# A change to a kernel

A Trainium2 kernel in raw Bass. Each change is traced through the code before it is run; then its result is given, and at the end why.

## The inputs

From the reference program:

~~~python
D_MODEL = 1024
BATCH = 1
SEQ = 128
DEPTH = 2
DEC_BATCH = 1
DEC_SEQ = 512
PAST_LEN = 128
GRID_W = 64
HEAD_DIM = 64
N_HEADS = 8
N_KV_HEADS = 2
ATTN_WIDTH = N_HEADS * HEAD_DIM
KV_WIDTH = N_KV_HEADS * HEAD_DIM
POOL_WIDTH = D_MODEL - ATTN_WIDTH
POOL_WINDOWS = (2, 4, 8, 16)
N_POOL_GROUPS = 4
POOL_GROUP_DIM = POOL_WIDTH // N_POOL_GROUPS
IN_WIDTH = ATTN_WIDTH + 2 * KV_WIDTH + POOL_WIDTH
D_FF = 2816
CONV_WIDTH = 3
Q_BLOCK = 128
ROPE_THETA = 10000.0
EPS = 1e-6
N_MOD = 6
kernel_name = 'hybrid_attn_pool_diffusion_trunk'
_drawn_inputs = setup_inputs
def setup_inputs(seed: int = 0) -> dict:
    key = jax.random.key(seed)
    ks = jax.random.split(key, 24)
    nrm = jax.random.normal
    f32 = jnp.float32
    d = D_MODEL
    return {
        'x_prompt': nrm(ks[0], (BATCH, SEQ, d), f32),
        'x_sample': nrm(ks[1], (DEC_BATCH, DEC_SEQ, d), f32),
        'cache_k': nrm(ks[2], (DEC_BATCH, DEPTH, PAST_LEN, N_KV_HEADS, HEAD_DIM), f32),
        'cache_v': nrm(ks[3], (DEC_BATCH, DEPTH, PAST_LEN, N_KV_HEADS, HEAD_DIM), f32),
        'c': nrm(ks[4], (DEC_BATCH, d), f32),
        'c_ctx': nrm(ks[5], (d,), f32),
        'w_mod': nrm(ks[6], (DEPTH, d, N_MOD * d), f32) * (0.5 * d ** -0.5),
        'b_mod': nrm(ks[7], (DEPTH, N_MOD * d), f32) * 0.01,
        'norm1_g': 1.0 + 0.05 * nrm(ks[8], (DEPTH, d), f32),
        'w_in': nrm(ks[9], (DEPTH, d, IN_WIDTH), f32) * d ** -0.5,
        'q_norm_g': 1.0 + 0.05 * nrm(ks[10], (DEPTH, HEAD_DIM), f32),
        'k_norm_g': 1.0 + 0.05 * nrm(ks[11], (DEPTH, HEAD_DIM), f32),
        'w_pool': nrm(ks[12], (DEPTH, N_POOL_GROUPS, POOL_GROUP_DIM, POOL_GROUP_DIM), f32) * POOL_GROUP_DIM ** -0.5,
        'pool_scale': 1.0 + 0.05 * nrm(ks[13], (DEPTH, POOL_WIDTH), f32),
        'w_out': nrm(ks[14], (DEPTH, d, d), f32) * d ** -0.5,
        'norm2_g': 1.0 + 0.05 * nrm(ks[15], (DEPTH, d), f32),
        'w_up': nrm(ks[16], (DEPTH, d, 2 * D_FF), f32) * d ** -0.5,
        'conv_w': nrm(ks[17], (DEPTH, CONV_WIDTH, 2 * D_FF), f32) * CONV_WIDTH ** -0.5,
        'conv_b': nrm(ks[18], (DEPTH, 2 * D_FF), f32) * 0.01,
        'w_down': nrm(ks[19], (DEPTH, D_FF, d), f32) * D_FF ** -0.5,
        'final_norm_g': 1.0 + 0.05 * nrm(ks[20], (d,), f32),
    }
def setup_inputs(seed=0):
    import zlib
    import numpy as np
    out = dict(_drawn_inputs(seed))
    spreads = {}
    factors = {'cache_k': 8.0,
     'cache_v': 6.665,
     'b_mod': 3.696,
     'q_norm_g': 8.0,
     'pool_scale': 3.926,
     'conv_b': 8.0}
    for name, (base, spread) in spreads.items():
        noise = np.random.default_rng([zlib.crc32(name.encode()), seed]).standard_normal(out[name].shape)
        drawn = base * np.exp(spread * noise) if base else spread * noise
        out[name] = __import__('jax').numpy.asarray(drawn.astype(out[name].dtype))
    for name, factor in factors.items():
        out[name] = (out[name] * factor).astype(out[name].dtype)
    return out
~~~

## The kernel

This version passes the check below. Parts that the changes do not touch are left out, as marked.

~~~python
from contextlib import ExitStack
import numpy as np
import concourse.bass as bass
from concourse import mybir
F32 = mybir.dt.float32
F32R = mybir.dt.float32r
ALU = mybir.AluOpType
ACT = mybir.ActivationFunctionType
AX_X = mybir.AxisListType.X
P = 128
HALF = P // 2
QUAD = 32
# ... lines 13 to 19 left out
def shape_constants(n_prompt, n_sample, head_dim):
    ident = np.eye(P, dtype=np.float32)
# ... lines 22 to 37 left out
    fold = np.tile(np.eye(QUAD), (P // QUAD, P // QUAD))
# ... lines 39 to 41 left out
def build(nc, x_prompt, x_sample, cache_k, cache_v, c, c_ctx, w_mod, b_mod, norm1_g, w_in,
          q_norm_g, k_norm_g, w_pool, pool_scale, w_out, norm2_g, w_up, conv_w, conv_b,
          w_down, final_norm_g, consts, y_prompt, y_sample, new_k, new_v):
    DEPTH, D, IN_WIDTH = w_in.shape
# ... lines 46 to 55 left out
    NK = D // P
# ... lines 57 to 61 left out
    N_MOD = 6
# ... lines 63 to 88 left out
        at = 0 if b == 1 else NH // 2
# ... lines 90 to 96 left out
    GROUP_END = {end: i for i, (end, _, _) in enumerate(GROUPS)}
    with ExitStack() as ctx:
        def sb(name, shape, dt=F32, at=ctx):
            return at.enter_context(nc.sbuf_tensor(name, shape, dt))
        def sem(name):
            return ctx.enter_context(nc.semaphore(name))
# ... lines 103 to 106 left out
        mod_raw = sb("mod_raw", [P, 2, D])
        mod_acc = sb("mod_acc", [P, 2, D])
        mod_part = sb("mod_part", [P, 2, D // QUAD])
        n_const = consts.shape[1]
        cst = sb("cst", [P, n_const])
        ident, head_ones, ones = (cst[:, i * P:(i + 1) * P] for i in range(3))
        cos, sin = (cst[:, 3 * P + i * TS:3 * P + (i + 1) * TS] for i in range(2))
        fold = cst[:, n_const - P:n_const]
        edge = cst[:, 3 * P + 2 * TS:n_const - P].rearrange("p (g s e c) -> p g s e c", g=NPOOL, s=2, e=2)
        vec = sb("vec", [P, DEPTH, 3, P])
        mod = sb("mod", [P, DEPTH, N_MOD, 2, NK])
        gain = sb("gain", [P, DEPTH, 2, 2, NK])
# ... lines 119 to 125 left out
        ssum = sb("ssum", [P, T])
        v_feat = sb("v_feat", [P, T])
        prob = [sq[:, 0, :], sq[:, 1, :], v_feat[:, :]]
        small = sb("small", [P, 3, 4])
# ... lines 130 to 137 stand in the diff
        XE_SCALAR, XE_VECTOR = [4, 6], [0, 1, 2, 3, 5, 7]
        with ExitStack() as inputs:
            in_hi = sb("in_hi", [P, NK, T], F32R, at=inputs)
            in_lo = sb("in_lo", [P, NK, T], F32R, at=inputs)
            with ExitStack() as own:
# ... lines 143 to 150 stand in the diff
            with ExitStack() as own:
                qk = sb("qk", [P, 3, T], at=own)
                k_rstd = sb("k_rstd", [P, T], at=own)
                keys = sb("keys", [P, T + PAST], at=own)
                q_st = sb("q_st", [P, NH, T], F32R, at=own)
                k_hi = sb("k_hi", [P, KV // HD, T + PAST], F32R, at=own)
                k_lo = sb("k_lo", [P, KV // HD, T + PAST], F32R, at=own)
                rope = sb("rope", [P, 2, TS], at=own)
                prob_t = sb("prob_t", [P, 2, T], at=own)
# ... lines 160 to 162 left out
                U_W = U_S + TS + PAD
                u = sb("u", [P, NPOOL, U_W], at=own)
                tree = sb("tree", [P, 2, U_W], at=own)
            prob_place = [prob_t[:, 0, :], prob_t[:, 1, :], tree[:, 0, 0:T], tree[:, 1, 0:T]]
            with ExitStack() as own:
                conv = sb("conv", [P, 2, T], at=own)
                act_hi = sb("act_hi", [P, FG, T], F32R, at=own)
                act_lo = sb("act_lo", [P, FG, T], F32R, at=own)
                silu_a = sb("silu_a", [P, T], at=own)
                w_own_up = [act_lo[:, :, :].rearrange("p g t -> p (g t)")[:, T + i * NK * P:T + (i + 1) * NK * P]
                            .rearrange("p (k n) -> p k n", k=NK) for i in range(6)]
        with ExitStack() as own:
            yout = sb("yout", [P, NT, D], at=own)
            yf = sb("yf", [P, 2, T], at=own)
        pair = [ctx.enter_context(nc.psum_tensor(f"pair{i}", [P, 2 * 512], F32)) for i in range(4)]
# ... lines 178 to 180 left out
        V_BMOD, V_CONVB, V_N1, V_N2, V_PS, V_QG, V_KG = (0, 0), (0, 48), (0, 92), (0, 100), (0, 108), (0, 112), (0, 113)
# ... lines 182 to 185 left out
        def v(L, place, i, n=1):
            return vec[:, L, place[0], ds(place[1] + i, n)]
        s_const, s_rows, s_x = sem("const_loaded"), sem("rows_loaded"), [sem(f"x_loaded{b}") for b in range(5)]
        s_crow = sem("cond_rows_loaded")
        s_vec_t, s_vec = sem("vec_transposed"), sem("vec_ready")
        s_cond, s_eps = sem("cond_ready"), sem("eps_ready")
# ... lines 192 to 198 stand in the diff
        s_lin, s_free = sem("lin_done"), sem("lin_free")
        s_gain, s_mfirst = sem("gain_ready"), sem("first_used")
        s_xsq = sem("x_squares_summed")
        s_mraw = [sem(f"mod_loaded{i}") for i in range(2)]
        s_macc, s_mred, s_mod = sem("mod_accumulated"), sem("mod_reduced"), sem("mod_ready")
# ... lines 204 to 224 left out
        s_first, s_const0 = [sem(f"first_loaded{i}") for i in range(8)], sem("ident_loaded")
# ... lines 226 to 241 left out
        def o_place(G):
            _, b, pairs = GROUPS[G]
            at = ((G // 2 + (1 if b == 0 else 0)) % 2) * 512
            src = pair[3][:, at:at + len(pairs) * P].rearrange("p (t c) -> p t c", t=len(pairs))
# ... lines 246 to 277 left out
        def _(sp):
            def load_w(n, s, src, nk):
                if not isinstance(n, int) or n >= 2:
                    sp.wait_ge(s_wlo, n - 1)
                sp.dma_start(w_raw[:, s, 0:nk, :], src).then_inc(s_raw[s], 16)
            def load_mod(C, k, s):
                if C is None:
                    return
                if not isinstance(k, int) or unit(C, k) >= 2:
# ... lines 287 to 303 stand in the diff
            def load_in(L, n):
                load_w(tile_in(L) + n, n % 2, w_in_v[L][:, :, IN_COLUMN[n]:IN_COLUMN[n] + P], NK)
            def load_out(L, m):
                load_w(tile_out(L) + m, m % 2, w_out_v[L][:, :, m * P:(m + 1) * P], NK)
            for i, src in enumerate((c_ctx, c.rearrange("a d -> (a d)"))):
                sp.dma_start(cond_rows[i * NK:(i + 1) * NK, :], src.rearrange("(r c) -> r c", c=P)).then_inc(s_crow, 16)
            sp.dma_start(ident, consts[:, 0:P]).then_inc(s_const0, 16)
            sp.dma_start(fold, consts[:, n_const - P:n_const]).then_inc(s_const0, 16)
# ... lines 312 to 321 stand in the diff
            load_second(0)
            load_second(1)
            for L in range(DEPTH):
                if L > 0:
                    sp.wait_ge(s_o, L * NU)
                sp.dma_start(past[:, 0, :], cache_k[0, L].rearrange("t h d -> t (h d)")).then_inc(s_past, 16)
                sp.dma_start(past[:, 1, :], cache_v[0, L].rearrange("t h d -> t (h d)")).then_inc(s_past, 16)
                sp.dma_start(wp[:, :, :], w_pool[L].rearrange("g c d -> c g d")).then_inc(s_wp, 16)
                for n in range(N_IN):
                    if n + 4 < N_IN:
                        load_in(L, n + 4)
# ... lines 333 to 336 left out
                if L == 0:
                    sp.wait_ge(s_second, NK)
# ... lines 339 to 357 left out
                for g in range(NG):
                    A, B, C = mlp_chunks(L, g)
# ... lines 360 to 387 left out
                    elif L + 1 < DEPTH:
                        for n in range(4):
                            load_in(L + 1, n)
            for i, b in enumerate(Y_VECTOR):
                sp.wait_ge(s_yn, i + 1)
                dst = y_prompt[0] if b == 0 else y_sample[0, (b - 1) * P:b * P, :]
                sp.dma_start(dst, yout[:, b, :]).then_inc(s_out, 16)
            sp.wait_ge(s_out, 16 * (NT + 2 * DEPTH))
        @block.gpsimd
        def _(pool):
# ... lines 398 to 405 left out
            def add_squares(i, m):
# ... lines 407 to 411 left out
                pool.tensor_tensor(ssum[:, :], ssum[:, :], sq_slot(m), ALU.add).then_inc(s_ss, 1)
            def sq_slot(m):
                return sq[:, m % 2, :]
            def add_halves(i):
                pool.wait_ge(s_ss, adds(i - 1) + NK - 2)
                pool.wait_ge(s_sqa, 2 * i - 1)
                pool.tensor_tensor(ssum[:, A_LO:A_HI], ssum[:, A_LO:A_HI], sq[:, 0, A_LO:A_HI], ALU.add).then_inc(s_ssa, 1)
                for m in range(NK - 2, NK if i % 2 == 1 else NK - 1):
                    pool.wait_ge(s_ss, adds(i - 1) + m)
                    pool.wait_ge(s_sq, (i - 1) * NK + m + 1)
                    pool.tensor_tensor(ssum[:, 0:EDGE], ssum[:, 0:EDGE], sq[:, m % 2, 0:EDGE], ALU.add).then_inc(s_ss, 1)
            pool.memset(cond_cols, 0.0).then_inc(s_c32z, 1)
            for L in range(DEPTH):
# ... lines 425 to 431 stand in the diff
                for at in (0, U_P + TP, U_S + TS):
                    pool.memset(u[:, :, at:at + PAD], 0.0).then_inc(s_upad, 1)
                done = L * sum(range(1, NPOOL + 1))
# ... lines 435 to 437 left out
                for g in range(NPOOL):
                    pool.wait_ge(s_u, 2 * (L * NPOOL + g + 1))
                    src, lo, hi = u[:, g, :], 0, U_W
                    for r in range(g + 1):
                        left, right = (1, 0) if r == 0 else (2 ** (r - 1), 2 ** (r - 1))
                        lo, hi = lo + left, hi - right
# ... lines 444 to 448 left out
                        pool.tensor_tensor(dst[:, lo:hi], src[:, lo - left:hi - left], src[:, lo + right:hi + right],
                                           ALU.add).then_inc(s_tstep, 1)
                        done += 1
                        src = dst
                    pool.wait_ge(s_tstep, done)
                    for s, (at, n) in enumerate(((U_P, TP), (U_S, TS))):
                        for e_, a0 in enumerate((at, at + n - PAD)):
                            pool.tensor_tensor(src[:, a0:a0 + PAD], src[:, a0:a0 + PAD], edge[:, g, s, e_, :],
                                               ALU.mult).then_inc(s_tree, 1)
                for e in range(NE):
# ... lines 459 to 463 left out
                    pool.tensor_tensor(rope[:, 1, :], rope[:, 0, :], sin, ALU.mult).then_inc(s_rp, 1)
                    pool.tensor_tensor(tgt, tgt, cos, ALU.mult).then_inc(s_rp, 1)
                    pool.wait_ge(s_rp, 2 * E + 2)
                    pool.tensor_tensor(tgt, tgt, rope[:, 1, :], ALU.add).then_inc(s_qk, 1)
# ... lines 468 to 471 left out
                for g in range(NG):
                    def gate(j, L=L, g=g):
# ... lines 474 to 476 left out
                        pool.tensor_tensor(silu_a[:, :], silu_a[:, :], conv[:, 1, :], ALU.mult).then_inc(s_act, 1)
# ... lines 478 to 489 left out
        def _(act_e):
            def hi(n, s, nk):
# ... lines 492 to 494 left out
                act_e.activation(w_hi[:, s, 0:nk, :], w_raw[:, s, 0:nk, :], ACT.Copy).then_inc(s_whi, 1)
            def slot_loads(n, s):
                return n // 2 + 1 if isinstance(n, int) else (n - s) // 2 + 1
            def hi_own(n):
                s = n % 2
                act_e.wait_ge(s_raw[s], 16 * slot_loads(n, s))
                act_e.activation(own_place(n)[0], w_raw[:, s, 0:NK, :], ACT.Copy).then_inc(s_whi, 1)
            def hi_at(base, i, s, nk):
                act_e.wait_ge(s_raw[s], 16 * (i + (base // 2 + 1)))
                act_e.wait_ge(s_lin, 2 * i + (base + s - 1))
                act_e.activation(w_hi[:, s, 0:nk, :], w_raw[:, s, 0:nk, :], ACT.Copy).then_inc(s_whi, 1)
# ... lines 506 to 520 left out
            def std_a(i):
                act_e.wait_ge(s_stata, i)
                act_e.activation(rtok[:, A_TILES[0]:NT], pair[3][:, A_TILES[0]:NT], ACT.Sqrt, bias=eps[:, 0:1],
                                 scale=1.0 / D).then_inc(s_sda, 1)
            def std_b(i):
                act_e.wait_ge(s_stat, i)
                act_e.activation(rtok[:, 0:A_TILES[0]], pair[3][:, 0:A_TILES[0]], ACT.Sqrt, bias=eps[:, 0:1],
                                 scale=1.0 / D).then_inc(s_sd, 1)
            def norm(i, L, which, n, upd, early, after):
# ... lines 530 to 536 left out
                act_e.wait_ge(s_mod, L * N_MOD + 3 * which + 1)
                for k in range(NK):
                    for ci, a, b in SEG_A:
                        act_e.wait_ge(s_nta, (i - 1) * NK + k + 1)
                        act_e.activation(in_hi[:, k, a:b], norm_t[:, k % 2, a:b], ACT.Identity,
                                         bias=mod[:, L, 3 * which, ci, k:k + 1]).then_inc(s_hhia, 1)
# ... lines 543 to 552 left out
                for k in range(NK):
                    for ci, a, b in SEG_B:
                        act_e.wait_ge(s_nt, 2 * (i * NK + k) + 1 + ci)
                        act_e.activation(in_hi[:, k, a:b], norm_t[:, k % 2, a:b], ACT.Identity,
                                         bias=mod[:, L, 3 * which, ci, k:k + 1]).then_inc(s_hhi, 1)
                if early:
                    act_e.wait_ge(s_raw[1], 16 * slot_loads(n + 5, 1))
                    act_e.wait_ge(s_lin, n + 2)
                    act_e.activation(w_hi[:, 1, 0:NK, :], w_raw[:, 1, 0:NK, :], ACT.Copy).then_inc(s_whi, 1)
            for src, at, n, t in ((b_mod, 0, 48, 0), (conv_b, 48, 44, 0), (norm1_g, 92, NK, 0), (norm2_g, 100, NK, 0),
                                  (pool_scale, 108, NPOOL, 0)):
                act_e.dma_start(rows[at:at + n, :, t, :], src.rearrange("l (r c) -> r l c", c=P)).then_inc(s_rows, 16)
            act_e.wait_ge(s_vec_t, 1)
            act_e.wait_ge(s_c32z, 1)
            act_e.activation(cond_cols[:, :, 0:2], pair[2][0:P, 0:2 * NK].rearrange("p (c k) -> p k c", c=2),
                             ACT.Silu).then_inc(s_c32, 1)
            act_e.activation(cond[:, :, :].rearrange("p a b -> p (a b)"), pair[2][0:P, 0:2 * NK], ACT.Silu).then_inc(s_cond, 1)
            for src, at in ((q_norm_g, 112), (k_norm_g, 113)):
                for i in range(2):
                    act_e.dma_start(rows[at:at + 1, :, 0, i * HD:(i + 1) * HD],
                                    src.rearrange("l (r c) -> r l c", r=1)).then_inc(s_rows, 16)
# ... lines 574 to 584 left out
            for k in XE_SCALAR:
                act_e.wait_ge(s_xt, k + 1)
                act_e.activation(x[:, k, :], pair[k % 2][:, 0:T], ACT.Copy).then_inc(s_xe, 1)
            act_e.wait_ge(s_eps, 2)
            act_e.wait_ge(s_xsq, NT)
            act_e.activation(rtok[:, :], rtok[:, :], ACT.Sqrt, bias=eps[:, 0:1], scale=1.0 / D).then_inc(s_sd, 1)
            for L in range(DEPTH):
                act_e.wait_ge(s_vec_t, L + 2)
                for t in range(3):
                    ins = act_e.activation(vec[:, L, t, 0:N_ROWS[t]], pair[L][:, t * P:t * P + N_ROWS[t]], ACT.Copy)
                ins.then_inc(s_vec, 1)
# ... lines 596 to 605 stand in the diff
                    act_e.wait_ge(s_h, 2 * (k - 1))
                for ci, a, b in SEG:
                    act_e.activation(sq[:, k % 2, a:b], xhat[:, k, a:b], ACT.Identity,
                                     scale=gain[:, 0, 0, ci, k:k + 1],
                                     bias=mod[:, 0, 0, ci, k:k + 1]).then_inc(s_nt, 1)
                act_e.wait_ge(s_nt, 2 * (k + 1))
                act_e.activation(in_hi[:, k, :], sq[:, k % 2, :], ACT.Copy).then_inc(s_hhi, 2)
            for L in range(DEPTH):
# ... lines 614 to 622 left out
                def q_hi(e, heads=(0, 1)):
                    act_e.wait_ge(s_qk, L * NE + e + 1)
                    for i in heads:
                        a = i * HALF
                        act_e.activation(q_st[a:a + HALF, 2 * (e - 1) + i, :], qk[a:a + HALF, e % 3, :],
                                         ACT.Copy).then_inc(s_qs_hi, 1)
                for n in range(N_IN):
                    N = tile_in(L) + n
                    if L == 0 and n == NK + 1:
                        act_e.wait_ge(s_second, NK)
                        act_e.activation(second_rows, pair[3][:, 512:1024], ACT.Copy).then_inc(s_srow, 1)
                    act_e.wait_ge(s_lin, N + 1)
                    e = e_of(n)
                    if e is not None:
# ... lines 637 to 639 left out
                        elif L > 0:
# ... lines 641 to 646 left out
                        if e == 0:
                            act_e.activation(qk[:, 0, :], lin[n % 2], ACT.Copy).then_inc(s_free, 1)
                        else:
                            act_e.activation(qk[:, e % 3, :], lin[n % 2], ACT.Copy, scale=v(L, V_QG, 0)).then_inc(s_free, 1)
                    elif n == IN_V:
                        act_e.activation(v_feat[:, :], lin[n % 2], ACT.Copy).then_inc(s_free, 1)
# ... lines 653 to 656 left out
                    if n == IN_Q + 1:
# ... lines 658 to 661 left out
                        act_e.activation(val[:, :, :], pair[2][:, 0:T].rearrange("p (t c) -> p t c", t=NT),
                                         ACT.Copy).then_inc(s_val, 1)
                        act_e.activation(keys[:, TP:TP + PAST], pair[2][:, T:T + P], ACT.Copy).then_inc(s_pk, 1)
# ... lines 665 to 668 left out
                        for g in range(KV // HD):
                            for a in (g * HALF, (1 - g) * HALF):
                                act_e.activation(k_hi[a:a + HALF, g, :], keys[g * HALF:(g + 1) * HALF, :],
                                                 ACT.Copy).then_inc(s_ks_hi, 1)
                    if n == IN_Q + 2:
                        act_e.wait_ge(s_kt, L + 1)
                        act_e.activation(k_out[:, :], pair[2][:, T:T + P], ACT.Copy).then_inc(s_kout, 1)
# ... lines 676 to 687 left out
                for i in range(NU + 4):
# ... lines 689 to 701 left out
                    if 2 <= i < NU + 2:
# ... lines 703 to 707 left out
                        act_e.activation(prob_place[j % 4][:, 0:nkeys], pair[2][:, 0:nkeys], ACT.Copy).then_inc(s_pte, 1)
                    if i - 4 in GROUP_END:
                        src, dst = o_place(GROUP_END[i - 4])
                        act_e.wait_ge(s_o, L * NU + i - 3)
                        act_e.activation(in_hi[dst], src, ACT.Copy).then_inc(s_ohi, 1)
# ... lines 713 to 768 left out
            def gained(m, a, b, upto, sem_):
                act_e.wait_ge(s_yt, upto)
                act_e.activation(yf[:, m % 2, a:b], x[:, m, a:b], ACT.Copy, scale=v(0, V_FIN, m)).then_inc(sem_, 1)
# ... lines 772 to 796 left out
        def _(dve):
# ... lines 798 to 801 left out
            def o_low(L, G):
                src, dst = o_place(G)
                dve.wait_ge(s_ohi, L * NO + G + 1)
                dve.tensor_tensor(in_lo[dst], src, in_hi[dst].bitcast(F32), ALU.subtract).then_inc(s_olo, 1)
            def lo(n, s, nk):
                dve.wait_ge(s_whi, n + 1)
                if isinstance(n, int) and n in OWN:
                    hi_, lo_ = own_place(n)
                    dve.tensor_tensor(lo_, w_raw[:, s, 0:nk, :], hi_.bitcast(F32), ALU.subtract).then_inc(s_wlo, 1)
                    return
                dve.tensor_tensor(w_lo[:, s, 0:nk, :], w_raw[:, s, 0:nk, :], w_hi[:, s, 0:nk, :].bitcast(F32),
                                  ALU.subtract).then_inc(s_wlo, 1)
# ... lines 814 to 818 left out
            def mod_unit_at(C, k, s, half, first, conds=(0, 1)):
# ... lines 820 to 824 left out
                for ci in conds:
                    if first:
                        dve.tensor_scalar(mod_acc[:, ci, :], mod_raw[:, s, :], cond[:, ci, 0:1], None,
                                          ALU.mult).then_inc(s_macc, 1)
                    else:
                        dve.wait_ge(s_macc, 2 * k + (2 * unit(C, 0) + ci - 1))
                        dve.scalar_tensor_tensor(out=mod_acc[:, ci, :], in0=mod_raw[:, s, :],
                                                 scalar=cond[:, ci, ds(k, 1)], in1=mod_acc[:, ci, :],
                                                 op0=ALU.mult, op1=ALU.add).then_inc(s_macc, 1)
# ... lines 834 to 842 left out
            def mod_finish(C):
                if C is None:
                    return
                L, ch = C // N_MOD, C % N_MOD
# ... lines 847 to 862 left out
                ins.then_inc(s_mod, 1)
                if ch % 3 == 1:
                    dve.wait_ge(s_mod, C + 1)
# ... lines 866 to 869 left out
                    ins.then_inc(s_gain, 1)
            def norm(i, L, which, n, res, C, early, after):
                def scaled(k, half):
                    for ci, a, b in SEG_A if half == 0 else SEG_B:
# ... lines 874 to 878 left out
                        dve.scalar_tensor_tensor(out=norm_t[:, k % 2, a:b], in0=x[:, k, a:b],
                                                 scalar=gain[:, L, which, ci, k:k + 1], in1=lin[3][:, a:b],
                                                 op0=ALU.mult, op1=ALU.mult).then_inc(s_nta if half == 0 else s_nt, 1)
                def low(k, half):
                    for ci, a, b in SEG_A if half == 0 else SEG_B:
# ... lines 884 to 887 left out
                        dve.scalar_tensor_tensor(out=in_lo[:, k, a:b], in0=norm_t[:, k % 2, a:b],
                                                 scalar=mod[:, L, 3 * which, ci, k:k + 1],
                                                 in1=in_hi[:, k, a:b].bitcast(F32),
                                                 op0=ALU.add, op1=ALU.subtract).then_inc(s_ha if half == 0 else s_h, 1)
# ... lines 892 to 900 left out
                dve.wait_ge(s_gain, 2 * L + which + 1)
# ... lines 902 to 930 left out
            def residual_a(i, s, L, ch, m):
                dve.wait_ge(s_lina, 2 * (i - 1) + s + 1)
                for ci, a, b in SEG_A:
                    ins = dve.scalar_tensor_tensor(out=x[:, m, a:b], in0=lin[s][:, a:b],
                                                   scalar=mod[:, L, ch, ci, m:m + 1], in1=x[:, m, a:b],
                                                   op0=ALU.mult, op1=ALU.add)
                ins.then_inc(s_xa, 1)
            def residual_b(N, s, L, ch, m):
                dve.wait_ge(s_lin, N + 1)
                for ci, a, b in SEG_B:
                    ins = dve.scalar_tensor_tensor(out=x[:, m, a:b], in0=lin[s][:, a:b],
                                                   scalar=mod[:, L, ch, ci, m:m + 1], in1=x[:, m, a:b],
                                                   op0=ALU.mult, op1=ALU.add)
                ins.then_inc(s_xupd, 1)
            def residual(N, s, L, ch, m):
                dve.wait_ge(s_lin, N + 1)
                for ci, a, b in SEG:
                    ins = dve.scalar_tensor_tensor(out=x[:, m, a:b], in0=lin[s][:, a:b],
                                                   scalar=mod[:, L, ch, ci, m:m + 1], in1=x[:, m, a:b],
                                                   op0=ALU.mult, op1=ALU.add)
# ... lines 951 to 958 left out
            for k in range(NK):
# ... lines 960 to 962 left out
                    dve.wait_ge(s_xe_dve, XE_VECTOR.index(k) + 1)
                dve.tensor_tensor(xhat[:, k, :], x[:, k, :], lin[3], ALU.mult).then_inc(s_xhat, 1)
            dve.wait_ge(s_vec, 1)
# ... lines 966 to 981 stand in the diff
                def k_norm():
                    dve.wait_ge(s_qsd, 2 * L + 1)
                    dve.reciprocal(k_rstd[:, :], k_rstd[:, :]).then_inc(s_qrs, 1)
                    dve.wait_ge(s_qrs, 2 * L + 1)
                    dve.wait_ge(s_free, L * (N_IN - NPOOL) + 1)
                    for d, a, b in ((keys[:, 0:TP], 0, TP), (keys[:, TP + PAST:], TP, T)):
                        ins = dve.scalar_tensor_tensor(out=d, in0=qk[:, 0, a:b], scalar=v(L, V_KG, 0),
                                                       in1=k_rstd[:, a:b], op0=ALU.mult, op1=ALU.mult)
                    ins.then_inc(s_kn, 1)
                    dve.wait_ge(s_kn, L + 1)
                def q_recip():
# ... lines 993 to 995 left out
                    dve.tensor_scalar(rq[:, 1, :], rq[:, 0, :], -1.0, None, ALU.mult).then_inc(s_nrq, 1)
# ... lines 997 to 1011 left out
                def window_end(g):
                    dve.wait_ge(s_tree, 4 * (L * NPOOL + g + 1))
                    for at, n in ((U_P, TP), (U_S, TS)):
                        ins = dve.scalar_tensor_tensor(out=u[:, g, at:at + n], in0=tree[:, g % 2, at:at + n],
                                                       scalar=1.0 / WINDOWS[g], in1=u[:, g, at:at + n],
                                                       op0=ALU.mult, op1=ALU.subtract)
# ... lines 1018 to 1023 left out
                for n in range(N_IN):
                    N = tile_in(L) + n
                    dve.wait_ge(s_lin, N + 1)
                    if n < NPOOL:
                        if n == 0:
                            dve.wait_ge(s_upad, 3 * (L + 1))
                        src = lin[2 if n == 2 else n % 2]
                        dve.tensor_copy(u[:, n, U_P:U_P + TP], src[:, 0:TP]).then_inc(s_u, 1)
                        dve.tensor_copy(u[:, n, U_S:U_S + TS], src[:, TP:T]).then_inc(s_u, 1)
# ... lines 1033 to 1040 left out
                    if n == IN_Q + 1:
                        for g in range(KV // HD):
                            for i, a in enumerate((g * HALF, (1 - g) * HALF)):
                                dve.wait_ge(s_ks_hi, (L * 2 + g) * 2 + 1)
                                own = slice(g * HALF, (g + 1) * HALF)
# ... lines 1046 to 1058 left out
                for i in range(NU + 1):
                    if i < NU:
# ... lines 1061 to 1063 left out
                        dve.tensor_reduce(small[:, i % 3, 3:4], lin[i % 2][:, 0:nkeys], AX_X, ALU.max).then_inc(s_max, 1)
# ... lines 1065 to 1071 left out
                    if i > 0:
# ... lines 1073 to 1077 left out
                        dve.tensor_scalar(prob[j][:, 0:nkeys], prob[j][:, 0:nkeys],
                                          small[:, j, 2:3], None, ALU.mult).then_inc(s_prob, 1)
# ... lines 1080 to 1086 left out
                for m in range(N_OUT - 2):
                    N = tile_out(L) + m
                    if m == 0:
                        dve.wait_ge(s_mod, L * N_MOD + 3)
# ... lines 1091 to 1098 left out
                for g in range(NG):
                    base = tile_up(L, g)
                    A, B, C = mlp_chunks(L, g)
                    def up_iter(j, nxt, nk, chunk=None, j0=0, L=L, g=g, base=base):
                        n = (L * NG + g) * FG + j
                        for s in range(2):
                            dve.wait_ge(s_ctr, 2 * n + s + 1)
                            tap = 4 * (2 * n + s)
                            for r, (t, sh) in enumerate(((0, -1), (2, 1))):
                                for ci, a, b in SEG:
# ... lines 1109 to 1111 left out
                                    ins = dve.scalar_tensor_tensor(
                                        out=conv[:, s, d0:d1], in0=up_result(g, j, s)[:, d0 + sh:d1 + sh],
                                        scalar=v(L, V_TAP[t], s * NF + g * FG + j), in1=conv[:, s, d0:d1],
                                        op0=ALU.mult, op1=ALU.add).then_inc(s_tap, 1)
# ... lines 1116 to 1136 left out
                    dve.wait_ge(s_mod, (L + 1) * N_MOD)
# ... lines 1138 to 1153 left out
            def scaled(b):
                dve.tensor_scalar(yout[:, b, 0:n_copied(b) * P], yout[:, b, 0:n_copied(b) * P], rtok[:, b:b + 1], None, ALU.mult)
                dve.tensor_scalar(yout[:, b, n_copied(b) * P:D], y_rest(b), rtok[:, b:b + 1], None, ALU.mult).then_inc(s_yn, 1)
# ... lines 1157 to 1177 left out
        def _(pe):
# ... lines 1179 to 1327 left out
            def mod_reduce(C):
# ... lines 1329 to 1331 left out
                pe.wait_ge(s_mod, C)
                pe.matmul(pair[2][:, MODP:MODP + 2 * D // QUAD], fold, mod_part[:, :, :].rearrange("p i b -> p (i b)"),
                          start=True, stop=True).then_inc(s_mred, 1)
            def keep_busy(n, dst=pair[2][:, 0:P]):
                for _ in range(n):
                    pe.matmul(dst, ident, ident, start=True, stop=True)
            def y_transpose(m):
# ... lines 1339 to 1341 left out
                for b in range(NT):
                    ins = pe.transpose(y_place(m)[:, b * P:(b + 1) * P], yf[:, m % 2, b * P:(b + 1) * P], ident)
                ins.then_inc(s_yt, 1)
            def y_transpose_a():
                pe.wait_ge(s_ya, 2)
                pe.wait_ge(s_ye, NK - 2)
                for b in A_TILES:
                    for m in (NK - 2, NK - 1):
                        ins = pe.transpose(y_rest(b)[:, m % 2 * P:(m % 2 + 1) * P], yf[:, m % 2, b * P:(b + 1) * P], ident)
                ins.then_inc(s_yta, 1)
            def y_transpose_b(m):
# ... lines 1353 to 1357 left out
                for b in B_TILES:
                    dst = pair[2][:, b * P:(b + 1) * P] if m == NK - 2 else y_rest(b)
                    ins = pe.transpose(dst, yf[:, m % 2, b * P:(b + 1) * P], ident)
                ins.then_inc(s_yt7, 1)
            y_hooks = {(0, 0): lambda: y_transpose(NK - 3), (0, 6): y_transpose_a, (1, 5): lambda: y_transpose_b(NK - 2)}
# ... lines 1363 to 1383 stand in the diff
                for j in range(4):
                    ins = pe.matmul(pair[3][j * QUAD:(j + 1) * QUAD, 512:1024], cond_cols[:, k, :],
                                    second_place[k % 2][:, j * 512:(j + 1) * 512], start=k == 0, stop=k == NK - 1)
# ... lines 1387 to 1389 left out
            pe.transpose(pair[2][:, 0:2 * NK], cond_rows[:, :], ident[0:2 * NK, 0:2 * NK]).then_inc(s_vec_t, 1)
# ... lines 1391 to 1397 left out
            for k in range(NK):
                if k >= 2:
                    x_emptied(k - 2)
                for b in range(NT):
                    if k == 0:
# ... lines 1403 to 1411 stand in the diff
                x_emptied(NK - 2 + L)
                for t in range(3):
# ... lines 1414 to 1422 stand in the diff
                    ins = product(lin[2], head_ones, sq[:, E % 2, :], True, True)
                else:
                    if E % NE == 1:
# ... lines 1426 to 1429 left out
                                        start=True, stop=True)
                ins.then_inc(s_qst, 1)
            for L in range(DEPTH):
# ... lines 1433 to 1442 stand in the diff
                else:
                    first_three(2 * L, tile_in(L), [(w_hi[:, s, :, :], w_lo[:, s, :, :]) for s in range(2)] + [w_third_in],
                                False)
                for n in range(3, N_IN):
# ... lines 1447 to 1457 left out
                    if L == 0 and n == NK + 1:
                        pe.wait_ge(s_srow, 1)
                        for t in range(4):
                            ins = pe.transpose(pair[3][:, 512 + t * P:512 + (t + 1) * P], second_rows[:, t * P:(t + 1) * P], ident)
                        ins.then_inc(s_st, 1)
                    if n == IN_Q:
# ... lines 1464 to 1466 left out
                        for b in range(NT):
                            pe.transpose(pair[2][:, b * P:(b + 1) * P], v_feat[:, b * P:(b + 1) * P], ident)
                        pe.transpose(pair[2][:, T:T + P], past[:, 0, :], ident).then_inc(s_vt, 1)
                    if n == IN_Q + 2:
                        pe.wait_ge(s_pk, L + 1)
                        pe.wait_ge(s_kn, L + 1)
                        pe.transpose(pair[2][:, T:T + P], keys[:, 0:P], ident).then_inc(s_kt, 1)
# ... lines 1474 to 1570 left out
                for g in range(NG):
                    base = tile_up(L, g)
                    A, B, C = mlp_chunks(L, g)
# ... lines 1574 to 1634 left out
~~~

## The check

Each version is built for the chip and then run in the instruction-level simulator with its race detector on. The run must end, and the outputs must be finite and agree with the reference within bounds. A version can fail by a data race, a semaphore race, a deadlock, NaN or inf, wrong values, a read of memory that it has not written, or a refusal by the build. The simulator fills memory that was never written with NaN and refuses most reads of bytes that still belong to an earlier tile.

## Change 1, to the kernel above

~~~diff
--- before.py
+++ after.py
@@ -130,8 +130,9 @@
         rtok = sb("rtok", [P, NT])
         rq = sb("rq", [P, 2, NQ * NT * 2])
         cond_cols = ssum[:, 0:NK * QUAD].rearrange("p (k r) -> p k r", k=NK)
-        first_rows = mod_acc[:, 1, 0:512].rearrange("p (s c) -> p s c", s=2)
+        first_rows = mod_acc[:, 1, :].rearrange("p (s c) -> p s c", s=2)
         first_gain = sb("first_gain", [P, NK])
+        first_sum = sb("first_sum", [P, 2, 4, 2])
         second_place = [t[:, :, :].rearrange("p s d -> p (s d)") for t in (mod_raw, mod_acc)]
         second_rows = mod_acc[:, 0, 0:512]
         Y_SCALAR, Y_VECTOR = [4, 1], [3, 0, 2]
@@ -143,8 +144,8 @@
                 xin = sb("xin", [P, NT, D], at=own)
                 rows = sb("rows", [P, DEPTH, 3, P], at=own)
                 cond_rows = sb("cond_rows", [2 * NK, P], at=own)
-                N_FIRST = 6
-                w_first = sb("w_first", [P, N_FIRST, 2, NK, P], at=own)
+                N_FIRST = 3
+                w_first = sb("w_first", [P, N_FIRST, 2, NK, 2 * P], at=own)
                 xhat = xin[:, :, :].rearrange("p b d -> p (b d)").rearrange("p (k t) -> p k t", k=NK)
             with ExitStack() as own:
                 norm_t = sb("norm_t", [P, 2, T], at=own)
@@ -192,7 +193,7 @@
         s_xt, s_xe, s_xe_dve = sem("x_transposed"), sem("x_evacuated"), sem("x_evacuated_by_vector")
         s_c32, s_c32z = sem("cond_columns_ready"), sem("cond_columns_cleared")
         s_frow, s_fcol, s_fmod = sem("first_rows_copied"), sem("first_columns_done"), sem("first_feature_ready")
-        s_fgain = sem("first_gain_ready")
+        s_fgain, s_fsum = sem("first_gain_ready"), sem("first_columns_summed")
         s_xhat = sem("x_scaled")
         s_raw = [sem(f"w_loaded{i}") for i in range(2)]
         s_whi, s_wlo = sem("w_hi_ready"), sem("w_lo_ready")
@@ -287,17 +288,19 @@
                     sp.wait_ge(s_macc, 2 * k + (2 * unit(C, 0) - 2))
                 L, ch = C // N_MOD, C % N_MOD
                 sp.dma_start(mod_raw[:, s, :], w_mod[L, ds(k * P, P), ch * D:(ch + 1) * D]).then_inc(s_mraw[s], 16)
-            def load_first(k):
-                if k >= N_FIRST:
-                    sp.wait_ge(s_mfirst, k - N_FIRST + 1)
-                for ch in range(2):
-                    src = w_mod[0][:, ch * D + k * P:ch * D + (k + 1) * P].rearrange("(i p) n -> p i n", p=P)
-                    sp.dma_start(w_first[:, k % N_FIRST, ch, :, :], src).then_inc(s_first[k], 16)
+            def load_first(f):
+                if f >= N_FIRST:
+                    sp.wait_ge(s_mfirst, f - N_FIRST + 1)
+                for h in range(2):
+                    for ch in range(2):
+                        src = w_mod[0][h * D // 2:(h + 1) * D // 2, ch * D + f * 2 * P:ch * D + (f + 1) * 2 * P]
+                        sp.dma_start(w_first[:, f % N_FIRST, ch, h * NK // 2:(h + 1) * NK // 2, :],
+                                     src.rearrange("(i p) n -> p i n", p=P)).then_inc(s_first[2 * f + h], 16)
             def load_second(k):
                 if k == 0:
                     sp.wait_ge(s_xsq, NT)
                 elif k == 1:
-                    sp.wait_ge(s_fcol, NK)
+                    sp.wait_ge(s_fcol, NK // 2)
                 else:
                     sp.wait_ge(s_second, k - 1)
                 sp.dma_start(second_place[k % 2], w_mod[0, k * P:(k + 1) * P, 2 * D:4 * D]).then_inc(s_sld[k % 2], 16)
@@ -312,10 +315,11 @@
             for b in range(NT):
                 src = x_prompt[0] if b == 0 else x_sample[0, (b - 1) * P:b * P, :]
                 sp.dma_start(xin[:, b, :], src).then_inc(s_x[b], 16)
-            for k in range(NK):
-                load_first(k)
-                if 1 <= k <= 2:
-                    load_in(0, k - 1)
+            load_first(0)
+            for n in range(2):
+                load_in(0, n)
+            for f in range(1, NK // 2):
+                load_first(f)
             for n in range(2, 4):
                 load_in(0, n)
             sp.dma_start(cst[:, P:n_const - P], consts[:, P:n_const - P]).then_inc(s_const, 16)
@@ -425,7 +429,7 @@
                 if L > 0:
                     pool.wait_ge(s_lin, tile_in(L))
                 else:
-                    pool.wait_ge(s_mfirst, NK)
+                    pool.wait_ge(s_mfirst, NK // 2)
                     pool.wait_ge(s_sd, 1)
                     pool.wait_ge(s_xt, NK)
                     pool.wait_ge(s_vec, DEPTH)
@@ -596,10 +600,12 @@
             for n in range(2):
                 hi(n, n, NK)
             for k in range(NK):
-                act_e.wait_ge(s_mfirst, k + 1)
-                if k >= 2:
-                    act_e.wait_ge(s_fcol, k - 1)
-                act_e.activation(first_rows[:, k % 2, :], pair[2][:, k % 2 * 512:k % 2 * 512 + 2 * P], ACT.Copy).then_inc(s_frow, 1)
+                if k % 2 == 0:
+                    f = k // 2
+                    act_e.wait_ge(s_mfirst, f + 1)
+                    if f >= 2:
+                        act_e.wait_ge(s_fcol, f - 1)
+                    act_e.activation(first_rows[:, f % 2, :], pair[2][:, f % 2 * 512:(f % 2 + 1) * 512], ACT.Copy).then_inc(s_frow, 1)
                 act_e.wait_ge(*((s_fmod, k + 1) if k < NK - 1 else (s_gain, 1)))
                 act_e.wait_ge(s_xhat, k + 1)
                 if k >= 2:
@@ -966,16 +972,21 @@
             dve.scalar_tensor_tensor(out=first_gain[:, :], in0=v(0, V_BMOD, NK, NK), scalar=1.0, in1=v(0, V_N1, 0, NK),
                                      op0=ALU.add, op1=ALU.mult).then_inc(s_fgain, 1)
             dve.wait_ge(s_fgain, 1)
+            for n in range(2):
+                lo(n, n, NK)
             for k in range(NK):
-                dve.wait_ge(s_fcol, k + 1)
-                at = k % 2 * 512 + 2 * P
-                ins = dve.tensor_scalar(mod[:, 0, 0, :, k], pair[2][:, at:at + 2], v(0, V_BMOD, k), None, ALU.add)
-                if k == NK - 1:
-                    ins.then_inc(s_mod, 2)
-                dve.tensor_scalar(gain[:, 0, 0, :, k], pair[2][:, at + 2:at + 4], v(0, V_N1, k), first_gain[:, k:k + 1],
-                                  ALU.mult, ALU.add).then_inc(*((s_fmod, 1) if k < NK - 1 else (s_gain, 1)))
-                if k < 2:
-                    lo(k, k, NK)
+                if k % 2 == 0:
+                    f = k // 2
+                    dve.wait_ge(s_fcol, f + 1)
+                    part = pair[2][:, f % 2 * 512:(f % 2 + 1) * 512].rearrange("p (t j r) -> p t r j", t=4, j=4)
+                    dve.tensor_reduce(first_sum[:, f % 2, :, :], part[:, :, 0:2, :], AX_X, ALU.add).then_inc(s_fsum, 1)
+                    dve.wait_ge(s_fsum, f + 1)
+                    for m in (k, k + 1):
+                        ins = dve.tensor_scalar(mod[:, 0, 0, :, m], first_sum[:, f % 2, m % 2, :], v(0, V_BMOD, m), None, ALU.add)
+                        if m == NK - 1:
+                            ins.then_inc(s_mod, 2)
+                        dve.tensor_scalar(gain[:, 0, 0, :, m], first_sum[:, f % 2, 2 + m % 2, :], v(0, V_N1, m),
+                                          first_gain[:, m:m + 1], ALU.mult, ALU.add)                           .then_inc(*((s_fmod, 1) if m < NK - 1 else (s_gain, 1)))
                 dve.wait_ge(s_hhi, 2 * (k + 1))
                 dve.tensor_tensor(in_lo[:, k, :], sq[:, k % 2, :], in_hi[:, k, :].bitcast(F32), ALU.subtract).then_inc(s_h, 2)
             for L in range(DEPTH):
@@ -1363,21 +1374,22 @@
             def h_wait(i):
                 return (lambda k: pe.wait_ge(s_hhi, 2 * (i * NK + k + 1)),
                         lambda k: pe.wait_ge(s_h, 2 * (i * NK + k + 1)))
-            def first_sums(k):
-                pe.wait_ge(s_first[k], 16 * 2)
-                if k >= 2:
-                    pe.wait_ge(s_fmod, k - 1)
-                for i in range(NK):
-                    j = i % 4
-                    ins = pe.matmul(pair[2][j * QUAD:(j + 1) * QUAD, k % 2 * 512:k % 2 * 512 + 2 * P].rearrange("p (c n) -> p c n", c=2),
-                                    cond_cols[:, i, :], w_first[:, k % N_FIRST, :, i, :], start=i < 4, stop=i >= 4)
-                ins.then_inc(s_mfirst, 1)
-            def first_columns(k):
-                pe.wait_ge(s_frow, k + 1)
-                at = k % 2 * 512 + 2 * P
-                for ch in range(2):
-                    ins = pe.matmul(pair[2][:, at + 2 * ch:at + 2 * ch + 2], first_rows[:, k % 2, ch * P:(ch + 1) * P], fold[:, 0:2],
-                                    start=True, stop=True)
+            def first_bank(f):
+                return pair[2][:, f % 2 * 512:(f % 2 + 1) * 512]
+            def first_sums(f, h):
+                pe.wait_ge(s_first[2 * f + h], 16 * 2)
+                if f >= 2 and h == 0:
+                    pe.wait_ge(s_fsum, f - 1)
+                for i in range(4):
+                    ins = pe.matmul(first_bank(f)[i * QUAD:(i + 1) * QUAD, :].rearrange("p (c n) -> p c n", c=2),
+                                    cond_cols[:, 4 * h + i, :], w_first[:, f % N_FIRST, :, 4 * h + i, :],
+                                    start=h == 0, stop=h == 1)
+                if h == 1:
+                    ins.then_inc(s_mfirst, 1)
+            def first_columns(f):
+                pe.wait_ge(s_frow, f + 1)
+                for t in range(4):
+                    ins = pe.transpose(first_bank(f)[:, t * P:(t + 1) * P], first_rows[:, f % 2, t * P:(t + 1) * P], ident)
                 ins.then_inc(s_fcol, 1)
             def mod_second(k):
                 pe.wait_ge(s_sld[k % 2], 16 * (k // 2 + 1))
@@ -1403,9 +1415,9 @@
                         pe.wait_ge(s_x[b], 16)
                     ins = pe.transpose(pair[k % 2][:, b * P:(b + 1) * P], xin[:, b, k * P:(k + 1) * P], ident)
                 ins.then_inc(s_xt, 1)
+            first_sums(0, 0)
             pe.wait_ge(s_rstd, 1)
             spread_tiles(range(NT)).then_inc(s_bc, 1)
-            first_sums(0)
             N_ROW_DMAS = 5 + 4 + 3 + DEPTH
             pe.wait_ge(s_rows, 16 * N_ROW_DMAS)
             for L in range(DEPTH):
@@ -1414,9 +1426,8 @@
                     ins = pe.transpose(pair[L][:, t * P:t * P + N_ROWS[t]], rows[0:N_ROWS[t], L, t, :],
                                        ident[0:N_ROWS[t], 0:N_ROWS[t]])
                 ins.then_inc(s_vec_t, 1)
+            first_sums(0, 1)
             first_columns(0)
-            first_sums(1)
-            first_columns(1)
             def q_stat(E):
                 pe.wait_ge(s_qsq, E + 1)
                 if E % NE == 0:
@@ -1433,10 +1444,19 @@
                 if L == 0:
                     pe.wait_ge(s_vec, DEPTH)
                     def first_ahead(k):
-                        if k >= 1 and k + 1 < NK:
-                            first_columns(k + 1)
-                        if k + 2 < NK:
-                            first_sums(k + 2)
+                        if k == 2:
+                            first_sums(1, 0)
+                            first_sums(1, 1)
+                            first_columns(1)
+                        elif k == 3:
+                            first_sums(2, 0)
+                        elif k == 4:
+                            first_sums(2, 1)
+                            first_columns(2)
+                            first_sums(3, 0)
+                        elif k == 5:
+                            first_sums(3, 1)
+                            first_columns(3)
                     linear_pair(tile_in(L), NK, in_hi, in_lo, *h_wait(2 * L), first_ahead)
                     linear_third(tile_in(L) + 2, NK, in_hi, in_lo, lin[2])
                     mod_second(0)
~~~

### Trace

1. The diff, hunk by hunk.
 - Views: `first_rows` widens to [P, 2, 512] over `mod_acc[:, 1, :]`; `first_sum` [P, 2, 4, 2] is new.
 - `w_first`: 3 slots of 256 columns instead of 6 of 128.
 - Semaphore `s_fsum` is new.
 - `load_first(f)`: four DMAs over `s_first[2f+h]`; `load_second(1)` waits for `s_fcol` 4.
 - Sync order: first(0), in 0 and 1, first(1..3).
 - Pool: `s_mfirst` target 4.
 - ACT: copies one 512-column bank on even k.
 - DVE: `lo(0)` and `lo(1)` move before the loop; a reduce into `first_sum` feeds mod and gain.
 - PE: `first_sums(f, h)`, and transposes in `first_columns`; `first_sums(0, 0)` moves before the `s_rstd` wait, `first_sums(0, 1)` after the row transposes; `first_ahead` gets a new schedule.

2. Space. Per partition, `w_first` was 6·2·8·128·4 = 49152 bytes and is 3·2·8·256·4 = 49152. `first_sum` adds 64 bytes. The growth is negligible.

3. Loads. For f=0, h=1, ch=1 the source is rows 512:1024, columns 1024:1280, going to `w_first[:, 0, 1, 4:8, :]`; both sides are [128, 4, 256]. Indices 2f+h run 0 to 7, and eight semaphores exist. Each gets two DMAs, 32 in all, and `pe.wait_ge(s_first[2 * f + h], 16 * 2)` waits for the full sum, which the Trainium skill's DMA page requires. f=3 reuses slot 0 after `s_mfirst` 1, raised by the last matmul of `first_sums(0, 1)`. Every reader of slot 0 is done by then.

4. Sums. The output is [32, 2, 256] in quadrant i of bank f%2: 512 fp32, exactly one bank. The moving operand is [P, 2, 256], the stationary [P, 32]. h=0 starts and h=1 adds with indices 4h+i, so all eight row blocks are covered once. Does something clear the bits between the halves? By the skill's PSUM page a start clears one bank × the written quadrants. For f=0 the row transposes between go to `pair[0]` and `pair[1]`. `spread_tiles` is left out, but its result is consumed from `lin[3]`. For f=2 the halves are split by step 3 of the linear pair, whose results are `lin[0]` and `lin[1]`. For f=3, `first_columns(2)` is not between its halves, and it writes bank 0 while f=3 uses bank 1. No printed line disturbs an open group.

5. The moved `first_sums(0, 0)`. Does it read `cond_cols` before it is written, or overwrite `pair[2][:, 0:16]` while ACT reads it? Formerly `s_rstd` stood in front. The x loop is still in front: at k=6, `x_emptied(k - 2)` is `x_emptied(4)`, and 4 is in `XE_SCALAR`, copied by ACT with `s_xe`. That copy stands on ACT after both Silu instructions, and the ACT queue is FIFO. The body of `x_emptied` is left out; its name and arguments, with that copy raising `s_xe`, point to that wait. The memset precedes through `s_c32z`. Both the read and the overwrite are then ordered.

6. Is `first_rows` free for its wider write? ACT writes after `s_mfirst` 1, which comes from `first_sums(0, 1)`, still after `pe.wait_ge(s_rstd, 1)`. So any square scratch of the norm is finished. The second write to slot 0 (f=2) waits for `s_fcol` 1, the transposes of f=0. `load_second(1)` overwrites all of `mod_acc` after `s_fcol` 4, the last transposes. Closed.

7. Columns. `first_columns(f)` waits for `s_frow` f+1, so ACT has left the bank before PE overwrites it. Block t covers ch = t//2, tile t%2. After the transpose, partition is feature and column 32j+r is quadrant j, condition r. The DVE view "p t r j" has strides 128, 1, 32; `[:, :, 0:2, :]` is [P, 4, 2, 4], reduced over j to [P, 4, 2], the shape of `first_sum[:, f % 2, :, :]`. One PSUM input on VectorE is legal. Mod takes m%2 (shift), gain takes 2+m%2 (scale); for m=5, f=2, these are t=1 and t=3, features 640 to 767. This equals the old fold sum.

8. Bank reuse. f=2 rewrites bank 0 after `s_fsum` 1, so the reduce has read it; f=3 rewrites bank 1 after `s_fsum` 2. h=1 follows h=0 on the same engine. The DVE read after write of `first_sum` has `dve.wait_ge(s_fsum, f + 1)`. `linear_third` into `lin[2]` comes after the pair has waited for `s_h` 16, a DVE instruction behind all four reduces.

9. Counts. `s_fmod` rises for m=0..6 to 7; m=7 raises `s_mod` by 2 and `s_gain` by 1. ACT at k waits k+1, and at 7 for `s_gain`. The mod write sits in front of the counted gain write on DVE. `s_mfirst` ends at 4, which Pool awaits before writing `u` over that region.

10. Could the cycle lock? ACT k=0 and 1 need `s_fcol` 1, given before the pair starts. ACT k=2 needs `s_mfirst` 2, issued only in `first_ahead(2)`. PE step 2 needs `s_hhi` 6. So the call must stand before the wait of step k. `linear_pair` is left out, so the position cannot be read. If it stands before: at k=2, `first_columns(1)` waits for `s_frow` 2, which ACT gives after h(1), independent of PE step 2. At k=4, `sums(2, 1)` and `columns(2)` need `s_frow` 3 after h(3), with features 2 and 3 ready from f=1. At k=5, `columns(3)` needs `s_frow` 4, after ACT finishes h(5), whose mod came from f=2. DVE and ACT need only `s_h`, `s_hhi` and `s_xhat` of each other. No cycle in that order. If it stands after the hi wait, step 2 hangs. The former schedule, columns(k+1) at k, fits both positions; the new one, with columns(2) at 4, fits the first.

11. The remaining loads: `load_in(0, 2)` waits for `s_wlo` 1 from `lo(0)`, now before the DVE loop and dependent only on `s_whi` 1, raised by ACT before its loop. `load_first(3)` stands in front and waits for `s_mfirst` 1, which of the loads needs only `ident`, `fold`, `cond_rows`, f=0 data, x and rows, none queued behind it on sync. Closed.

12. Weighing. Shapes, banks, counts and reuse close by printed lines. The riskiest new access is the early `first_sums(0, 0)`, closed by `x_emptied(4)` behind the Silus. The one open point is where `linear_pair` calls `first_ahead`; a late call would mean a hang. No printed line shows a fault, so a pass is forecast.

Verdict before the run: it passes the check (chance of passing: 77 in 100).

### Result

The version passed the check.

## Why change 1 passed

A near version deadlocked:

~~~text
DeadlockException: Deadlock detected!
simulate(): machine quiescent with 52 timeline(s) still parked — deadlock:
  core 0 I-1284: parked on SemWait { wait: SyncWait { sync_type: semaphore, id: 127, ant_name: Some("lin_done"), wait_mode: sem_ge_imm, wait_value: Some(3), wait_reg: None }, receive_overhead_ns: 4 }
  core 0 I-2974: parked on SemWait { wait: SyncWait { sync_type: semaphore, id: 189, ant_name: Some("pads_cleared"), wait_mode: sem_ge_imm, wait_value: Some(3), wait_reg: None }, receive_overhead_ns: 7 }
[cut]
~~~

From that version to this one:

~~~diff
--- before.py
+++ after.py
@@ -430,5 +430,5 @@
                     pool.wait_ge(s_lin, tile_in(L))
                 else:
-                    pool.wait_ge(s_mfirst, NK)
+                    pool.wait_ge(s_mfirst, NK // 2)
                     pool.wait_ge(s_sd, 1)
                     pool.wait_ge(s_xt, NK)
@@ -1449,9 +1449,13 @@
                             first_sums(1, 1)
                             first_columns(1)
-                        elif k == 3 or k == 5:
-                            first_sums((k + 1) // 2, 0)
-                        elif k == 4 or k == 6:
-                            first_sums(k // 2, 1)
-                            first_columns(k // 2)
+                        elif k == 3:
+                            first_sums(2, 0)
+                        elif k == 4:
+                            first_sums(2, 1)
+                            first_columns(2)
+                            first_sums(3, 0)
+                        elif k == 5:
+                            first_sums(3, 1)
+                            first_columns(3)
                     linear_pair(tile_in(L), NK, in_hi, in_lo, *h_wait(2 * L), first_ahead)
                     linear_third(tile_in(L) + 2, NK, in_hi, in_lo, lin[2])
~~~

The place most easily broken is a count. `first_sums` now raises `s_mfirst` only at `if h == 1:`, once for each of four f, so its final value is 4. Every waiter had to move to that scale. Pool's `pool.wait_ge(s_mfirst, NK // 2)` asks for exactly 4, and then `u` may be cleared over the region.

The near version kept `pool.wait_ge(s_mfirst, NK)`, that is 8, which no increment reaches. Pool never issues its three memsets, so "pads_cleared" never reaches 3. The parked I-2974 on that semaphore is likely the Vector engine at `dve.wait_ge(s_upad, 3 * (L + 1))`. That line follows `dve.wait_ge(s_lin, N + 1)`, so by this reading "lin_done" had reached 1. The linear pair had then yielded a result, and the near version's later `first_ahead` schedule was not what stopped it. The wait of I-1284 for "lin_done" 3 is likely downstream of the stalled Vector queue; the lines that would link it are left out.

The deciding rule comes from the code: a wait's target must not exceed the increments issued. The schedule edit alone, with the old Pool target, was not run.

The trace in hindsight. The forecast was right. Step 9 decided it: "`s_mfirst` ends at 4, which Pool awaits" closes the very count that stopped the near version. Two phrases of step 10 are wrong, without changing its conclusion. `sums(2, 1)` does not need `s_frow` 3: it waits only for `s_first[5]`, and ACT gives `s_frow` 3 after the `s_mfirst` 3 that it raises; only `columns(2)` needs it. ACT also needs `s_fmod` and `s_gain` of DVE, which step 9 counts, besides the semaphores that step 10 lists with "only".

The result settles the doubt in step 10: `first_ahead` must be called before step k's wait, since at k=2 it issues the sums that ACT needs for feature 2. Step 10 could not read this, because `linear_pair` is left out. Step 5 rested on the unseen body of `x_emptied`, and step 4 on the unseen `spread_tiles`. Step 6's "any square scratch" was also inferred. The simulator run found no race or wrong values there; it settles nothing about a chip.

To carry over. When a change regroups work so that a semaphore is raised fewer times, recount its final value and check every wait on it, on all engines, including waits that guard the reuse of the memory.
